# A change to a kernel

A Trainium2 kernel in raw Bass. Each change is traced through the code before it is run; then its result is given, and at the end why.

## The inputs

From the reference program:

~~~python
D_MODEL = 1024
BATCH = 1
SEQ = 1024
DEPTH = 1
DEC_BATCH = 8
DEC_SEQ = 8
PAST_LEN = 8192
PAGE_SIZE = 128
HEAD_DIM = 64
N_HEADS_A = D_MODEL // 128
WIDTH_A = N_HEADS_A * HEAD_DIM
WIDTH_B = D_MODEL - WIDTH_A
MIX_WIDTH = WIDTH_A + WIDTH_B
DILATED_BRANCHES = ((128, 1), (512, 4), (2048, 16))
WIN_MAX = 2048
CONV_WIDTH = 31
D_FF = 2816
N_MEM = 256
N_HEADS_X = 4
HEAD_DIM_X = D_MODEL // N_HEADS_X
EPS = 1e-6
kernel_name = 'hybrid_dilated_conformer_decoder_step'
_drawn_inputs = setup_inputs
def setup_inputs(seed: int = 0) -> dict:
    key = jax.random.key(seed)
    ks = iter(jax.random.split(key, 48))
    nrm = lambda shape, scale: jax.random.normal(next(ks), shape, jnp.float32) * scale
    gain = lambda shape: 1.0 + nrm(shape, 0.02)
    w_buf = min(WIN_MAX, PAST_LEN)
    L = DEPTH
    return {
        'x_prompt': nrm((BATCH, SEQ, D_MODEL), 1.0),
        'x_sample': nrm((DEC_BATCH, DEC_SEQ, D_MODEL), 1.0),
        'mem_prompt': nrm((BATCH, N_MEM, D_MODEL), 1.0),
        'cache_win_k': nrm((L, DEC_BATCH, w_buf, N_HEADS_A, HEAD_DIM), 1.0),
        'cache_win_v': nrm((L, DEC_BATCH, w_buf, N_HEADS_A, HEAD_DIM), 1.0),
        'cache_conv': nrm((L, DEC_BATCH, CONV_WIDTH - 1, WIDTH_B), 0.5),
        'cache_mem_k': nrm((L, DEC_BATCH, N_MEM, N_HEADS_X, HEAD_DIM_X), 1.0),
        'cache_mem_v': nrm((L, DEC_BATCH, N_MEM, N_HEADS_X, HEAD_DIM_X), 1.0),
        'ffn1_norm': gain((L, D_MODEL)),
        'ffn1_gate': nrm((L, D_MODEL, D_FF), D_MODEL ** -0.5),
        'ffn1_up': nrm((L, D_MODEL, D_FF), D_MODEL ** -0.5),
        'ffn1_down': nrm((L, D_FF, D_MODEL), D_FF ** -0.5),
        'mix_norm': gain((L, D_MODEL)),
        'w_in': nrm((L, D_MODEL, 3 * WIDTH_A + 2 * WIDTH_B), D_MODEL ** -0.5),
        'conv_w': nrm((L, CONV_WIDTH, WIDTH_B), CONV_WIDTH ** -0.5),
        'conv_b': nrm((L, WIDTH_B), 0.02),
        'conv_ln_g': gain((L, WIDTH_B)),
        'conv_ln_b': nrm((L, WIDTH_B), 0.02),
        'w_out': nrm((L, MIX_WIDTH, D_MODEL), MIX_WIDTH ** -0.5),
        'xattn_norm': gain((L, D_MODEL)),
        'mem_norm': gain((L, D_MODEL)),
        'w_cq': nrm((L, D_MODEL, N_HEADS_X * HEAD_DIM_X), D_MODEL ** -0.5),
        'w_ck': nrm((L, D_MODEL, N_HEADS_X * HEAD_DIM_X), D_MODEL ** -0.5),
        'w_cv': nrm((L, D_MODEL, N_HEADS_X * HEAD_DIM_X), D_MODEL ** -0.5),
        'w_co': nrm((L, N_HEADS_X * HEAD_DIM_X, D_MODEL), (N_HEADS_X * HEAD_DIM_X) ** -0.5),
        'ffn2_norm': gain((L, D_MODEL)),
        'ffn2_gate': nrm((L, D_MODEL, D_FF), D_MODEL ** -0.5),
        'ffn2_up': nrm((L, D_MODEL, D_FF), D_MODEL ** -0.5),
        'ffn2_down': nrm((L, D_FF, D_MODEL), D_FF ** -0.5),
        'final_norm': gain((D_MODEL,)),
    }
def setup_inputs(seed=0):
    import zlib
    import numpy as np
    out = dict(_drawn_inputs(seed))
    spreads = {}
    factors = {'ffn1_norm': 6.81,
     'mix_norm': 2.694,
     'conv_b': 3.682,
     'conv_ln_g': 50.52,
     'conv_ln_b': 59.304,
     'xattn_norm': 23.089,
     'mem_norm': 8.644,
     'ffn2_norm': 26.368,
     'final_norm': 25.104,
     'cache_win_k': 2.756,
     'cache_win_v': 3.339}
    for name, (base, spread) in spreads.items():
        noise = np.random.default_rng([zlib.crc32(name.encode()), seed]).standard_normal(out[name].shape)
        drawn = base * np.exp(spread * noise) if base else spread * noise
        out[name] = __import__('jax').numpy.asarray(drawn.astype(out[name].dtype))
    for name, factor in factors.items():
        out[name] = (out[name] * factor).astype(out[name].dtype)
    return out
~~~

## The kernel

This version passes the check below. Parts that the changes do not touch are left out, as marked.

~~~python
from collections import defaultdict
from contextlib import ExitStack
import concourse.bass as bass
import numpy as np
from concourse import mybir
F32 = mybir.dt.float32
F32R = mybir.dt.float32r
ALU = mybir.AluOpType
ACT = mybir.ActivationFunctionType
AX = mybir.AxisListType
P = 128
D = 1024
KT = D // P
SEQ, NB, TS = 1024, 8, 8
TSAMP = NB * TS
T = SEQ + TSAMP
# ... lines 17 to 23 left out
CONVW = 31
PAD = CONVW - 1
NMEM, HX, HDX = 256, 4, 256
# ... lines 27 to 33 left out
QT = SEQ // P
MT = NMEM // P
# ... lines 36 to 77 left out
def decoder_layer(nc, I, O):
    ctx = ExitStack()
    def sem(name):
        return ctx.enter_context(nc.semaphore(name))
    def alloc(stack, name, shape, dt=F32):
        return stack.enter_context(nc.sbuf_tensor(name, shape, dt))
    z = nc.dram_tensor("z_scratch", (20 * P, T), F32).ap()
    zx = nc.dram_tensor("zx_scratch", (KT * P, T), F32).ap()
    mix = nc.dram_tensor("mix_scratch", (KT * P, T), F32).ap()
# ... lines 87 to 89 left out
    raw = alloc(ctx, "raw", [P, 2, KT, P])
    wh = alloc(ctx, "wh", [P, SLOTS - 1, KT, P], F32R)
# ... lines 92 to 105 left out
    with ExitStack() as g:
# ... lines 107 to 130 left out
        with ExitStack() as f:
# ... lines 132 to 134 left out
            small = alloc(f, "small", [60, P])
            taps_in = alloc(f, "taps_in", [CONVW, WA])
            diag = alloc(f, "diag", [P, QT + 1, P])
            tstat = alloc(f, "tstat", [P, 3, MT + QT + 1])
            xlast = alloc(f, "xlast", [TSAMP, D])
# ... lines 140 to 145 stand in the diff
            xk = alloc(f, "xk", [P, 2, 2, NMEM])
            xv = alloc(f, "xv", [P, 2, 2, HDX])
        with ExitStack() as f:
            mixin = alloc(f, "mixin", [P, NC, KT, 384])
        with ExitStack() as f:
            Us = alloc(f, "Us", [P, CT, NB, PAD + TS])
            U = alloc(f, "U", [P, CT, T])
# ... lines 153 to 232 left out
    raw_full = [sem("raw_full0"), sem("raw_full1")]
    w_hi = sem("w_hi")
    w_split = sem("w_split")
    unit_done = sem("unit_done")
# ... lines 237 to 239 left out
    W = {n: I[n].rearrange("o (k p) n -> p (o k) n", p=P) for n in
# ... lines 241 to 243 left out
    UNIT = {}
    u = 0
    for n, k in plan:
        UNIT[n] = u
        u += k
    COL = UNIT
    def unit_hi(w):
        return wh[:, w] if w < SLOTS - 1 else wh3[:]
    def unit_lo(w):
        return wl[:, w] if w < SLOTS - 1 else wl3[:]
# ... lines 254 to 257 left out
    def quadrant(q):
        return raw[:, q // 2, 4 * (q % 2):4 * (q % 2) + 4, :]
# ... lines 260 to 268 left out
    S = {n: Sems(n) for n in ("st", "mk", "conv", "pa", "sa", "xa", "xs")}
    def of_norm(nc_, split=True):
        return {"sq": KT * nc_, "summed": KT * nc_, "var": nc_, "std": nc_, "rstd": nc_,
                "t": KT * nc_ * split, "hi": KT * nc_ * split, "h": KT * nc_}
    def of_proj(n, stored):
        return {"part": 2 * n, "free": 3 * n} | {f"st{w}": 8 * stored for w in range(2)}
    MIX = [["in0", "gate", "down", "var"], ["in1", "up"], ["in2", "sg"]]
    of_split = {"hi": NC * KT, "h": NC * KT} | {n: 16 for names in MIX for n in names}
    NP, NS, ND = 12, 18, 4
    REST = FG - 1
    of_ffn = {f"in{q}": 16 * (2 + 1 + 3 * REST) for q in range(4)} | {
        "whi": NP + NS * REST, "lo": NP + NS * REST, "mix": 8 * REST, "gate": 12, "pp": 28 * REST, "up": 12 * REST,
        "part": 12 * REST, "sg": 6 + 8 * REST, "prod": 6 + 8 * REST, "hhi": 6 + 8 * REST, "hid": 6 + 8 * REST,
# ... lines 282 to 289 stand in the diff
                    ("n2", of_norm(NC) | {"var": NC * (KT - 2), "summed": NC}), ("f2", of_ffn), ("fin", {})):
        S[n] = Sems("g", shared, base)
        for name, v in adds.items():
            base[name] += v
    S["ys"] = Sems("st", S["st"].made, {n: MT + QT + 1 for n in ("ssq", "var", "std", "inv")})
    block = ctx.enter_context(nc.Block())
# ... lines 296 to 380 left out
    def tokens_of(m):
        if m < MT:
            return kvtok[:, m, :]
        return xtok[:, m - MT, :] if m < MT + QT else xlast[:]
# ... lines 385 to 388 left out
    def arrive(eng):
        eng.drain().then_inc(phase_end, 1)
    def barrier(eng, n):
        eng.drain().then_inc(phase_end, 1)
        eng.wait_ge(phase_end, 3 * n)
    @block.sync
    def _(sp):
        def load_unit(parity, split_needed, src, dst=None):
            sp.wait_ge(w_split, split_needed)
            sp.dma_start(raw[:, parity] if dst is None else dst, src).then_inc(raw_full[parity], 16)
        def ffn_loads(name, s):
            pair, down = (W[f"{name}_gate"], W[f"{name}_up"]), DOWN[f"{name}_down"]
            def load(q, src):
                sp.dma_start(quadrant(q), src).then_inc(s[f"in{q}"], 16)
            def load_pair(w, q, col):
                load(q, pair[w][:, 4 * (q % 2):4 * (q % 2) + 4, bass.ds(col + q // 2 * P, P)])
            def load_down(q, row):
                sp.dma_start(quadrant(q).rearrange("p k n -> p (k n)"),
# ... lines 407 to 413 stand in the diff
                load_pair(1, q, 0)
            for q in (0, 1, 2, 3):
                sp.wait_ge(s["lo"], lo + 4 + q + 1)
                load_down(q, 0)
            def rest(i):
                row = i * (2 * P) + 2 * P
                for n, q in enumerate((0, 2, 1, 3)):
                    sp.wait_ge(s["lo"], i * NS + (lo + NP - ND + n + 1))
                    load_pair(0, q, row)
                for w in range(2):
                    for q, need in ((2, 5), (3, 6), (0, 0), (1, 7)):
                        if need:
                            sp.wait_ge(s["lo"], i * NS + (lo + NP + 7 * w + need))
                        else:
                            sp.wait_ge(s["mix"], i * 8 + (mix_ + 4 * w + 4))
# ... lines 429 to 432 left out
            with sp.Fori(0, REST) as i:
                rest(i)
        def first_loads(name):
            for j in range(SLOTS):
                load_unit(j % 2, UNIT[name] + j + 1, W[name][:, :, j * P:(j + 1) * P])
        def col_loads(name, first=0):
            u0, n = UNIT[name] + first, dict(plan)[name] - first
            with sp.Fori(0, n // 4) as i:
                for j in range(4):
                    load_unit(j % 2, i * 4 + (u0 + j + 1), W[name][:, :, bass.ds(i * (4 * P) + (first + j) * P, P)])
        def in_loads():
            u0 = UNIT["w_in"]
            with sp.Fori(0, CT // 2) as i:
                for j in range(4):
                    load_unit(j % 2, i * 4 + (u0 + j + 1),
                              W["w_in"][:, :, bass.ds(i * (2 * P) + (3 * CT + j // 2 + CT * (j % 2)) * P, P)])
            with sp.Fori(0, 3 * CT // 4) as i:
                for j in range(4):
                    load_unit(j % 2, i * 4 + (u0 + 2 * CT + j + 1), W["w_in"][:, :, bass.ds(i * (4 * P) + j * P, P)])
        def load_mix(s, src, c, n):
            c0 = CHUNKS[c][0]
            kn = KT // len(MIX[c])
            for q, name in enumerate(MIX[c]):
                sp.dma_start(mixin[:, c, q * kn:(q + 1) * kn, 0:n], src[q * kn * P:(q + 1) * kn * P, c0:c0 + n]
                             .rearrange("(k p) t -> p k t", p=P)).then_inc(s[name], 16)
        L = S["load"]
        def load_tile(m):
            n, t = tile_rows(m), m - MT
# ... lines 461 to 478 stand in the diff
            sp.dma_start(small[c0:c0 + n, :], v).then_inc(L["small"], 16)
        sp.dma_start(taps_in[:], I["conv_w"].rearrange("o t c -> (o t) c")).then_inc(L["small"], 16)
        for u in range(4, 16):
            load_kv(u)
        N1 = S["f1"]
# ... lines 484 to 486 left out
        sp.wait_ge(N1["lo"], N1.base["lo"] + NP + NS * REST)
# ... lines 488 to 496 left out
        sp.wait_ge(unit_done, SLOTS + COL["w_out"])
# ... lines 498 to 546 left out
        M = S["so"]
# ... lines 548 to 565 left out
        sp.wait_ge(M["h"], M.base["h"] + NC * KT)
# ... lines 567 to 611 left out
        M = S["sc"]
        sp.wait_ge(Y["o_full"], 2)
        for c in range(NC):
            load_mix(M, mixx, c, CHUNKS[c][1] if c < NC - 1 else SEQ - CHUNKS[c][0])
        col_loads("w_co", SLOTS)
        N2 = S["f2"]
        ffn_loads("ffn2", N2)
        sp.wait_ge(N2["pp"], N2.base["pp"] + 28 + 28 * REST)
        sp.dma_start(gain[:], I["final_norm"].unsqueeze(0).to_broadcast([P, D])
                     ).then_inc(S["fin"]["small"], 16)
        F = S["fin"]
        yp = OUT["y_prompt"].rearrange("b t d -> (b t) d")
        for t in range(QT + 1):
            n = P if t < QT else TSAMP
            sp.wait_ge(F["tok"], F.base["tok"] + 2 * (t + 1))
# ... lines 627 to 629 left out
    @block.gpsimd
    def _(pool):
        pool.memset(ident[:], 0.0).then_inc(setup_done, 1)
        pool.memset(ones[:], 1.0).then_inc(setup_done, 1)
        pool.memset(eps, EPS).then_inc(setup_done, 1)
        pool.wait_ge(setup_done, 1)
# ... lines 636 to 649 stand in the diff
                pool.tensor_copy(ring_hi(r), quadrant(q)).then_inc(s["whi"], 1)
                pool.wait_ge(s["whi"], n)
                pool.tensor_tensor(ring_lo(r), quadrant(q), ring_hi(r).bitcast(F32), ALU.subtract).then_inc(s["lo"], 1)
            for n in range(NP):
                q = n % 4 if n < 8 else (0, 2, 1, 3)[n - 8]
                pool.wait_ge(s[f"in{q}"], s.base[f"in{q}"] + 16 * (n // 4 + 1))
                if n < RING:
                    pool.wait_ge(unit_done, UNIT[name] + n // 2 + 1)
                else:
                    pool.wait_ge(s["gate"], s.base["gate"] + {6: 5, 7: 5, 8: 6, 9: 6, 10: 11, 11: 11}[n])
                cut(q, n % RING, lo + n + 1)
            def rest(i):
                def slot_free(n):
# ... lines 663 to 665 left out
                    elif n < RING:
# ... lines 667 to 675 left out
                def add(w, j, out, a, b, op):
                    pool.tensor_tensor(out, a, b, op).then_inc(s["mix"], 1)
                    pool.wait_ge(s["mix"], i * 8 + (mix_ + 4 * w + j + 1))
                for w in range(2):
# ... lines 680 to 687 left out
                    add(w, 1, quadrant(0), quadrant(3), quadrant(0), ALU.subtract)
# ... lines 689 to 694 left out
                    add(w, 3, quadrant(1), quadrant(1), quadrant(0), ALU.subtract)
# ... lines 696 to 699 left out
            with pool.Fori(0, REST) as i:
                rest(i)
        def col_split(name, n, first=0, hi_here=True):
            u0, c0 = UNIT[name] + first, COL[name] + first
            with pool.Fori(0, n // 4) as i:
                for j in range(4):
                    if name == "w_in":
                        N1 = S["f1"]
                        if j == 0:
# ... lines 709 to 716 stand in the diff
                for p in range(2):
                    pool.wait_ge(A[f"in{p}"], i * 64 + 64)
                    pool.wait_ge(S["conv"]["ug"], CT)
                    pool.sem_inc(met, 1)
                    pool.tensor_copy(qs[:, p].rearrange("c (t r j) -> c t r j", r=DIL, j=FAR),
                                     qT[:, p].rearrange("c (t j r) -> c t r j", r=DIL, j=FAR)).then_inc(A["sorted"], 1)
                    for src, dst in ((kTp, kc), (vT, vc)):
# ... lines 724 to 727 left out
                            pool.sem_inc(met, 1)
                        pool.tensor_copy(dst[:, p].rearrange("c (r s) -> c r s", r=DIL),
                                         src[:, p].rearrange("c (s r) -> c r s", r=DIL)).then_inc(A["sorted"], 1)
        for name, n in plan:
            if name == "w_out":
# ... lines 733 to 739 stand in the diff
        pe.sem_inc(unit_done, SLOTS)
        pe.sem_inc(S["f1"]["pp"], 28)
        pe.sem_inc(S["pa"]["s_full"], WN)
        pe.sem_inc(S["sa"]["s_full"], 2)
        pe.wait_ge(setup_done, 4)
# ... lines 745 to 754 left out
        def ffn(s, sn, beside_last=None):
            lo, sg, hid, res = s.base["lo"], s.base["sg"], s.base["hid"], s.base["res"]
# ... lines 757 to 761 left out
            def plain(w, c, f):
                c0, n = CHUNKS[c]
                j = 6 * w + 2 * c + f
                if c == 0:
                    pe.wait_ge(s["lo"], lo + 4 * w + 2 * f + 2)
                if 4 <= j < 10:
                    pe.wait_ge(s["sg"], sg + j - 3)
# ... lines 769 to 777 left out
            def down(it, lo_need, hid_need, bank, by_rows, beside=None):
                for j in range(NC * KT):
# ... lines 780 to 784 left out
                    if d % 4 == 0 and c == 0:
                        pe.wait_ge(s["lo"], lo_need(d // 4))
# ... lines 787 to 798 left out
            def halved(i, beside=None):
                pp, cp, ad = s.base["pp"] + 28, s.base["up"], s.base["part"]
                for w in range(2):
                    one, two, three_ = ((0, 2, 4), (6, 4, 2))[w]
                    for m in range(7):
                        n = 7 * w + m
                        pe.wait_ge(s["lo"], i * NS + (lo + NP + n + 1))
# ... lines 806 to 861 left out
        def proj(name, s, nunits, chunks, ah, al, h_need, beside_last=None):
            u0 = UNIT[name]
            nc_ = len(chunks)
            def four(i, beside=None):
                for w in range(4):
                    pe.wait_ge(w_split, i * 4 + (u0 + w + 3))
                    for c, (c0, n) in enumerate(chunks):
# ... lines 869 to 876 left out
                        mm.then_inc(s["part"] if c < nc_ - 1 else unit_done, 1)
# ... lines 878 to 886 left out
        def out_proj(name, s, sn):
            u0 = UNIT[name]
# ... lines 889 to 895 left out
            for w in range(KT):
                pe.wait_ge(w_split, u0 + w + 3)
                for c, (c0, n) in enumerate(CHUNKS):
# ... lines 899 to 908 left out
                    mm.then_inc(s["part"] if c < NC - 1 else unit_done, 1)
            for c in range(1, NC):
                row_sum(c)
        def query_proj(s):
            u0 = UNIT["w_cq"]
            with pe.Fori(0, KT // 4) as i:
                for c, (c0, n) in enumerate(CHUNKS):
                    for w in range(4):
                        if c == 0:
                            pe.wait_ge(w_split, i * 4 + (u0 + w + 3))
# ... lines 919 to 924 left out
                        mm.then_inc(s["part"] if c < NC - 1 else unit_done, 1)
        L, Z, C, M = S["load"], S["st"], S["conv"], S["mk"]
        def mem_turn():
            for m in range(MT):
                pe.wait_ge(Z["scaled"], m + 1)
                for k in range(KT):
                    mm = pe.transpose(ps[:, k // 2, (k % 2) * NMEM + m * P:(k % 2) * NMEM + (m + 1) * P],
                                      kvtok[:, m, k * P:(k + 1) * P], ident[:])
            mm.then_inc(Z["mt"], 1)
        def x_turn(t):
            n, m = tile_rows(MT + t), MT + t
            pe.wait_ge(L[f"in{group_of(m)}"], 48)
            for h in range(2):
                if t >= 1:
                    pe.wait_ge(L["xin_free"], L.base["xin_free"] + 2 * t + h - 1)
                for k in range(4):
                    kk = 4 * h + k
                    mm = pe.transpose(ps[:, 4 + h, k * P:k * P + n], tokens_of(m)[:, kk * P:(kk + 1) * P],
                                      ident[0:n, 0:n])
                mm.then_inc(L["xt"], 1)
        def spread(t):
            n, c = tile_rows(MT + t), t // 3
            pe.wait_ge(Z["diag"], t + 1)
            if t == 0:
                pe.wait_ge(L["vecs"], L.base["vecs"] + 2)
            if c == 2:
                pe.wait_ge(S["n1"]["t"], S["n1"].base["t"] + KT)
            pe.matmul(ps[:, rs_bank(c), t % 3 * P:t % 3 * P + n], ones[0:n, :], diag[0:n, t, 0:n], start=True,
                      stop=True).then_inc(Z["spread"], 1)
        def kv_unit(u):
            pe.wait_ge(w_split, u + 3)
            if u == 0:
                pe.wait_ge(Z["mlo"], KT)
            if u >= 4:
                pe.wait_ge(M["kv_free"], u - 3)
            for k in range(KT):
                mm = three(ps[:, u % 4, 0:NMEM], unit_hi(u % 4)[:, k], unit_lo(u % 4)[:, k], mh[:, k], ml[:, k], k == 0,
                           k == KT - 1)
            mm.then_inc(unit_done, 1)
        def kv_tokens(j):
            src = (kvT, vvT)[j]
            pe.wait_ge(M["kv_free"], 8 * (j + 1))
            pe.wait_ge(S["n1"]["t"], S["n1"].base["t"] + NC * KT)
            for g_ in range(4):
                t, h = divmod(g_, 2)
                if 4 * j + g_ >= 2:
                    pe.wait_ge(M["tok"], 4 * j + g_ - 1)
                for k in range(4):
                    mm = pe.transpose(ps[:, 6 + g_ % 2, k * P:(k + 1) * P], src[:, 4 * h + k, t * P:(t + 1) * P],
                                      ident[:])
                mm.then_inc(M["tok_t"], 1)
        def turn_vectors():
            pe.wait_ge(L["small"], L.base["small"] + 16 * 10)
            pe.transpose(ps[:, 7, 0:60], small[:], ident[0:60, 0:60])
            for k in range(CT):
                mm = pe.transpose(ps[:, 7, 64 + k * CONVW:64 + (k + 1) * CONVW], taps_in[:, k * P:(k + 1) * P],
                                  ident[0:CONVW, 0:CONVW])
            mm.then_inc(L["vecs_t"], 1)
        def turn_cache():
            pe.wait_ge(C["cc_in"], 16)
            for k in range(CT):
                for a in range(2):
# ... lines 987 to 1006 stand in the diff
        for u in range(9, 14):
            kv_unit(u)
        kv_tokens(0)
# ... lines 1010 to 1016 stand in the diff
        norm(S["nm"], CHUNKS, sq3)
        pe.wait_ge(C["us"], CT)
        def ln_mean():
            pe.wait_ge(C["tap"], CT * CONVW)
            pe.wait_ge(C["sred"], CT)
# ... lines 1022 to 1356 left out
    def _(act):
        def norm(s, chunks, src, sqt, rst, tbt, hit, split=True):
# ... lines 1359 to 1372 left out
        def ffn(s):
            pg, pp, ad, sg, prod, hhi = (s.base[n] for n in ("gate", "pp", "part", "sg", "prod", "hhi"))
# ... lines 1375 to 1390 left out
            def hi(j):
# ... lines 1392 to 1411 left out
            def halved(i):
# ... lines 1413 to 1416 left out
                def silu_sum(n, f, t):
                    for c in range(2):
                        act.wait_ge(s["part"], i * 12 + (ad + 2 * n + c + 1))
                        act.activation(part(gated, f, t, c), part(gated, f, t, c), ACT.Silu).then_inc(s["sg"], 1)
                def hi_sum(n, f, t, bank):
                    for c in range(2):
                        act.wait_ge(s["prod"], i * 8 + (prod + 6 + 2 * n + c + 1))
                        act.copy(part(hidh, f, t, c), ps[:, bank + c, 0:CW]).then_inc(s["hhi"], 1)
# ... lines 1425 to 1430 left out
                for c in range(2):
                    act.wait_ge(s["pp"], i * 28 + (pp + 12 + c + 1))
                    act.activation(part(gated, 0, 1, c), ps[:, c, 0:CW], ACT.Silu).then_inc(s["sg"], 1)
# ... lines 1434 to 1442 left out
        def store_proj(name, s, stg, nunits, first, dst):
            with act.Fori(0, nunits // 4) as i:
                for w in range(4):
                    act.wait_ge(s[f"st{w % 2}"], s.base[f"st{w % 2}"] + i * 32 + 16 * (w // 2 + 1))
                    for c, (c0, n) in enumerate(CHUNKS):
# ... lines 1448 to 1450 left out
                        else:
                            act.wait_ge(unit_done, i * 4 + (SLOTS + COL[name] + first + w + 1))
# ... lines 1453 to 1458 left out
        def gate_units(s):
            C = S["conv"]
            with act.Fori(0, CT // 2) as i:
                for w in range(4):
                    k = bass.ds(i * 2 + w // 2, 1)
                    for c, (c0, n) in enumerate(CHUNKS):
# ... lines 1465 to 1467 left out
                        else:
                            act.wait_ge(unit_done, i * 4 + (SLOTS + COL["w_in"] + w + 1))
# ... lines 1470 to 1479 left out
        def tap_samples(k):
            C = S["conv"]
# ... lines 1482 to 1492 left out
        def ln_squares():
            C, N = S["conv"], S["ln"]
# ... lines 1495 to 1498 left out
        def ln_roots():
            C, N = S["conv"], S["ln"]
# ... lines 1501 to 1503 left out
        def ln_end():
            C = S["conv"]
# ... lines 1506 to 1513 left out
        def store_units(s):
            for u in range(3 * CT):
                w = u % 4
                act.wait_ge(s[f"st{w % 2}"], s.base[f"st{w % 2}"] + 16 * (u // 2 + 1))
                for c, (c0, n) in enumerate(CHUNKS):
                    if c < NC - 1:
                        act.wait_ge(s["part"], s.base["part"] + 2 * (2 * CT + u) + c + 1)
                    else:
                        act.wait_ge(unit_done, SLOTS + COL["w_in"] + 2 * CT + u + 1)
# ... lines 1523 to 1531 left out
        def split_input(s):
            for c, (c0, n) in enumerate(CHUNKS):
                kn = KT // len(MIX[c])
                for k in range(KT):
# ... lines 1536 to 1540 left out
                    act.copy(hh[:, k, c0:c0 + n], mixin[:, c, k, 0:n]).then_inc(s["hi"], 1)
        def out_norm(s, sn, beside_last=None):
# ... lines 1543 to 1553 left out
            for what, c, k in tail_order():
# ... lines 1555 to 1561 left out
                elif what == "tile":
                    j = c * KT + k
                    act.wait_ge(sn["t"], sn.base["t"] + j + 1)
                    act.copy(hh[:, k, c0:c0 + n], ps[:, 4 + j % 2, 0:n]).then_inc(sn["hi"], 1)
                    if beside_last is not None and c == 1 and k == KT - 1:
                        beside_last()
        def copy_queries(i, c):
            s, (c0, n) = S["nx"], CHUNKS[c]
            for w in range(4):
# ... lines 1571 to 1574 left out
                else:
                    act.wait_ge(unit_done, i * 4 + SLOTS + COL["w_cq"] + w + 1)
# ... lines 1577 to 1588 left out
        L, Z, M, N1 = S["load"], S["st"], S["mk"], S["n1"]
        def squares(m):
            n = tile_rows(m)
            act.wait_ge(L[f"in{group_of(m)}"], 32 if m < MT else 48)
# ... lines 1593 to 1600 left out
        def x_hi(j):
# ... lines 1602 to 1604 left out
            act.copy(hh[:, k, c0:c0 + n], ps[:, scaled_bank(j), 0:n]).then_inc(N1["hi"], 1)
        def kv_out(u):
            act.wait_ge(unit_done, SLOTS + u + 1)
            act.copy((kvT, vvT)[u // 8][:, u % 8, :], ps[:, u % 4, 0:NMEM]).then_inc(M["kv_free"], 1)
            if u == 7:
                act.wait_ge(M["kv_free"], 8)
                act.dma_start(mkT.rearrange("(k p) t -> p k t", p=P), kvT[:]).then_inc(M["mkst"], 16)
        def kv_tokens(j):
            if j == 1:
                act.wait_ge(M["kvst"], 16)
            for g_ in range(4):
                t, h = divmod(g_, 2)
                act.wait_ge(M["tok_t"], 4 * j + g_ + 1)
                act.copy(kvtok[:, t, 512 * h:512 * h + 512], ps[:, 6 + g_ % 2, :]).then_inc(M["tok"], 1)
            act.wait_ge(M["tok"], 4 * j + 4)
            act.dma_start(mem_o["kv"[j]], kvtok[:]).then_inc(M["kvst"], 16)
# ... lines 1621 to 1628 left out
        for m in range(MT):
# ... lines 1630 to 1633 left out
        for t in range(QT + 1):
            squares(MT + t)
            if t >= 1:
                root(MT + t - 1)
# ... lines 1638 to 1641 left out
        root(MT + QT)
        on_diagonal(QT - 1)
        on_diagonal(QT)
        act.wait_ge(L["xt"], L.base["xt"] + 2 * (QT + 1))
        for j in range(NC * KT):
            x_hi(j)
            if j % 2 and j < 20:
                kv_out(4 + j // 2)
        kv_tokens(0)
# ... lines 1651 to 1659 stand in the diff
        gate_units(S["nm"])
        store_units(S["nm"])
        arrive(act)
        C = S["conv"]
        for k in range(CT):
            act.wait_ge(C["ut"], k + 1)
# ... lines 1666 to 1679 left out
        arrive(act)
        act.sem_inc(A["kst"], 32)
        for i in range(H // 4):
# ... lines 1683 to 1703 left out
            def store(p):
                act.wait_ge(A["o_free"], i * WN + (2 + WP * (p + 1)))
                act.dma_start(mix[bass.ds(i * (2 * P) + p * P, P), 0:SEQ], oT[:, p]).then_inc(A[f"ost{p}"], 16)
# ... lines 1707 to 1838 left out
    def _(dve):
        def norm(s, chunks, src, sqt, rst, tbt, gain, hit, lot, split=True):
            def lo(j):
                c, k = divmod(j, KT)
                c0, n = chunks[c]
                dve.wait_ge(s["hi"], s.base["hi"] + j + 1)
                dve.tensor_tensor(lot[:, k, c0:c0 + n], tbt[:, j % 3, 0:n], hit[:, k, c0:c0 + n].bitcast(F32),
                                  ALU.subtract).then_inc(s["h"], 1)
            for what, c, m in norm_order(len(chunks)):
# ... lines 1848 to 1855 left out
                elif what == "tile":
# ... lines 1857 to 1864 left out
                    if split and j >= 1:
                        lo(j - 1)
            if split:
                lo(KT * len(chunks) - 1)
        def ffn(s, sn, beside_last=None):
            pg, pp, cp, ad, sg, prod, hhi, hid, dn = (
                s.base[n] for n in ("gate", "pp", "up", "part", "sg", "prod", "hhi", "hid", "down"))
# ... lines 1872 to 1881 left out
            def low(q, out, a, b):
                cast_wait(q)
                dve.tensor_tensor(out, a, b.bitcast(F32), ALU.subtract).then_inc(s["rstd"], 1)
            def differences(k):
                a = [ps[:, 4 + c, 0:CW] for c in range(2)]
                b = [ps[:, 6 + c, 0:CW] for c in range(2)]
# ... lines 1888 to 1893 stand in the diff
                    at = then(a[c], h22(c), h12(c), ALU.subtract, 0)
                    at = then(a[c], a[c], l22(c), ALU.add, at)
                    dve.wait_ge(s["sq"], at)
                    dve.tensor_tensor(a[c], a[c], l12(c), ALU.subtract).then_inc(s["summed"], 1)
                for c in range(2):
                    cast_wait(6 * k + c)
# ... lines 1900 to 1905 left out
                for c in range(2):
                    cast_wait(6 * k + 2 + c)
                    dve.wait_ge(s["rstd"], s.base["rstd"] + 6 * k + c + 1)
                    at = then(a[c], h21(c), b[c], ALU.subtract, 0)
# ... lines 1910 to 1914 left out
            def last_difference(n):
# ... lines 1916 to 1925 left out
                dve.tensor_tensor(out, out, l11, ALU.subtract).then_inc(s["summed"], 1)
# ... lines 1927 to 1929 left out
            def product(j):
# ... lines 1931 to 1934 left out
                dve.wait_ge(s["sg"], sg + j + 1)
                dve.tensor_tensor(out, out, gated[:, f, c0:c0 + n], ALU.mult).then_inc(s["prod"], 1)
            def lo(j):
                c, f = divmod(j, 2)
                c0, n = CHUNKS[c]
                dve.wait_ge(s["hhi"], hhi + j + 1)
                dve.tensor_tensor(hidl[:, f, c0:c0 + n], ps[:, (6 + j) % 4, 0:n], hidh[:, f, c0:c0 + n].bitcast(F32),
                                  ALU.subtract).then_inc(s["hid"], 1)
# ... lines 1943 to 1978 left out
            def halved(i, beside=None):
# ... lines 1980 to 1987 left out
                def hidden(n, bank, f, t):
                    for c in range(2):
# ... lines 1990 to 1993 left out
                        dve.wait_ge(s["sg"], i * 8 + (sg + 6 + 2 * n + c + 1))
                        dve.sem_inc(met, 1)
                        dve.tensor_tensor(ps[:, bank + c, 0:CW], ps[:, bank + c, 0:CW], part(gated, f, t, c), ALU.mult
                                          ).then_inc(s["prod"], 1)
                    for c in range(2):
                        dve.wait_ge(s["hhi"], i * 8 + (hhi + 6 + 2 * n + c + 1))
                        dve.tensor_tensor(part(hidl, f, t, c), ps[:, bank + c, 0:CW], part(hidh, f, t, c).bitcast(F32),
                                          ALU.subtract).then_inc(s["hid"], 1)
# ... lines 2002 to 2020 left out
        def split_input(s):
            for c, (c0, n) in enumerate(CHUNKS):
                for k in range(KT):
                    dve.wait_ge(s["hi"], s.base["hi"] + c * KT + k + 1)
                    dve.tensor_tensor(hl[:, k, c0:c0 + n], mixin[:, c, k, 0:n], hh[:, k, c0:c0 + n].bitcast(F32),
                                      ALU.subtract).then_inc(s["h"], 1)
        def add_proj(name, s, sn, gain):
            split_input(s)
            arrive(dve)
            def add(j):
# ... lines 2031 to 2034 left out
                else:
                    dve.wait_ge(unit_done, SLOTS + COL[name] + w + 1)
# ... lines 2037 to 2046 left out
            def lo(j):
                c, k = divmod(j, KT)
                c0, n = CHUNKS[c]
                dve.wait_ge(sn["hi"], sn.base["hi"] + j + 1)
                dve.tensor_tensor(hl[:, k, c0:c0 + n], ps[:, 4 + j % 2, 0:n], hh[:, k, c0:c0 + n].bitcast(F32),
                                  ALU.subtract).then_inc(sn["h"], 1)
# ... lines 2053 to 2078 left out
        dve.sem_inc(S["f1"]["res"], 4)
        dve.sem_inc(S["n1"]["free"], 4)
# ... lines 2081 to 2084 left out
        L, Z, C, N1 = S["load"], S["st"], S["conv"], S["n1"]
# ... lines 2086 to 2095 left out
        def x_out(t):
            n = tile_rows(MT + t)
            for h in range(2):
                dve.wait_ge(L["xt"], L.base["xt"] + 2 * t + h + 1)
                dve.tensor_copy(x[:, 4 * h:4 * h + 4, t * P:t * P + n],
                                ps[:, 4 + h, :].rearrange("p (k c) -> p k c", c=P)[:, :, 0:n]
                                ).then_inc(L["xin_free"], 1)
        def x_lo(j):
            c, k = divmod(j, KT)
            c0, n = CHUNKS[c]
            dve.wait_ge(N1["hi"], N1.base["hi"] + j + 1)
            dve.tensor_tensor(hl[:, k, c0:c0 + n], ps[:, scaled_bank(j), 0:n], hh[:, k, c0:c0 + n].bitcast(F32),
                              ALU.subtract).then_inc(N1["h"], 1)
        def x_tile(j):
            c, k = divmod(j, KT)
            c0, n = CHUNKS[c]
            if k == 0:
                dve.wait_ge(Z["spread"], 3 * (c + 1))
                dve.wait_ge(L["xin_free"], L.base["xin_free"] + 6 * (c + 1))
# ... lines 2115 to 2123 left out
        for m in range(MT):
            inverse(m)
            if m == 0:
                dve.wait_ge(S["mk"]["gain"], 16)
# ... lines 2128 to 2130 left out
        for k in range(KT):
            dve.wait_ge(Z["mhi"], k - k % 2 + 2)
            dve.tensor_tensor(ml[:, k, :], ps[:, k // 2, k % 2 * NMEM:(k % 2 + 1) * NMEM], mh[:, k, :].bitcast(F32),
                              ALU.subtract).then_inc(Z["mlo"], 1)
        for t in range(QT + 1):
            if t:
                x_out(t)
            variance(MT + t)
            if t >= 1:
                inverse(MT + t - 1)
            if t == 5:
                dve.wait_ge(L["vecs_t"], L.base["vecs_t"] + 1)
                dve.tensor_copy(vecs[:, 0:60], ps[:, 7, 0:60]).then_inc(L["vecs"], 1)
                dve.tensor_copy(taps[:], ps[:, 7, 64:64 + CT * CONVW].rearrange("p (k t) -> p k t", t=CONVW)
                                ).then_inc(L["vecs"], 1)
        inverse(MT + QT)
        dve.wait_ge(L["vecs"], L.base["vecs"] + 2)
# ... lines 2148 to 2156 stand in the diff
        for k in range(CT):
            dve.tensor_copy(Us[:, k, :, 0:PAD], ps[:, k // 2, (k % 2) * 240:(k % 2) * 240 + 240]
                            .rearrange("p (b t) -> p b t", t=PAD)).then_inc(C["us"], 1)
        dve.memset(U[:, :, 0:PAD], 0.0).then_inc(C["us"], 1)
        norm(S["nm"], CHUNKS, x, sq3, rs3, tb3, G_MIX, hh, hl)
        dve.wait_ge(C["us"], CT + 1)
# ... lines 2163 to 2167 left out
        for what, k, t in conv_order():
            if what == "sum":
                sum_samples(k)
            elif what == "glu":
# ... lines 2172 to 2177 left out
            else:
                bank = 4 + 2 * (k % 2)
                acc = ps[:, bank:bank + 2, :].rearrange("p b c -> p (b c)")
                src, dst, w = U[:, k, t:t + SEQ], acc if t < CONVW - 1 else ya[:, k, 0:SEQ], taps[:, k, t:t + 1]
# ... lines 2182 to 2190 left out
        for c, (c0, n) in enumerate(CHUNKS):
# ... lines 2192 to 2203 left out
        for c, (c0, n) in enumerate(CHUNKS):
# ... lines 2205 to 2207 left out
        for c, (c0, n) in enumerate(CHUNKS):
# ... lines 2209 to 2219 left out
        dve.wait_ge(unit_done, SLOTS + COL["w_out"])
# ... lines 2221 to 2274 left out
        for i in range(NB // SQ):
# ... lines 2276 to 2290 left out
            def swap(dst, src, need):
                for half in range(2):
                    dve.tensor_copy(sstat[64 * half:64 * half + 64, dst:dst + 1],
                                    sstat[64 - 64 * half:128 - 64 * half, src:src + 1]).then_inc(B["mx"], 1)
# ... lines 2295 to 2313 left out
            def output(q):
                dve.wait_ge(B["ot"], i * SQ + (q + 1))
                for hf in range(2):
                    rows_ = slice(64 * hf, 64 * hf + 64)
                    src = ps[rows_, 7, 0:CT * 80].rearrange("p (k c) -> p k c", c=80)[:, :, hf * TS:(hf + 1) * TS]
# ... lines 2319 to 2400 left out
        for i in range(2):
# ... lines 2402 to 2423 left out
            for h in range(HX):
                src = ps[:, 6 + h // 2, (h % 2) * 2 * P:(h % 2 + 1) * 2 * P].rearrange("p (k b c) -> p k b c", k=2, b=4)
# ... lines 2426 to 2482 left out
~~~

## The check

Each version is built for the chip and then run in the instruction-level simulator with its race detector on. The run must end, and the outputs must be finite and agree with the reference within bounds. A version can fail by a data race, a semaphore race, a deadlock, NaN or inf, wrong values, a read of memory that it has not written, or a refusal by the build. The simulator fills memory that was never written with NaN and refuses most reads of bytes that still belong to an earlier tile. The race detector takes semaphore waits and drains, with what follows from them, as order. Queue order serves between TensorE's matmuls and transposes, except in the row-tile case below; on another engine it does not order a compute instruction's write after an earlier compute instruction's read, whatever the distance. It also counts as data races, when nothing orders them, two engines on one PSUM bank and 32-partition quadrant, reads included; two matmuls from different row tiles of one tiling mode into one bank and quadrant; and two Pool instructions in which different Q7 cores both read or both write the same 16 partitions, the cores being counted from each operand's start partition. A wait on an engine's compute instruction covers its earlier compute instructions. Most reads of SBUF or PSUM bytes last written under another tensor's name are refused, padding included.

## Change 1, to the kernel above

~~~diff
--- before.py
+++ after.py
@@ -140,6 +140,7 @@
             vvT = alloc(f, "vvT", [P, KT, NMEM])
             kvT = alloc(f, "kvT", [P, KT, NMEM])
             kvtok = alloc(f, "kvtok", [P, 2, D])
+            raw_far = alloc(f, "raw_far", [P, 2, KT, P])
         with ExitStack() as f:
             stage = alloc(f, "stage", [P, 4, T])
             xq = [alloc(f, "xq0", [P, 2, SEQ])]
@@ -282,8 +283,9 @@
         "down": NC * KT * FG, "res": NC * KT * FG, "sq": 48, "summed": 32, "var": 32, "rstd": 32}
     of_tiles = {"t": NC * KT, "hi": NC * KT, "h": NC * KT}
     QUEUES = ("st0", "st1", "in3", "xt")
+    KV_FULL = ("sg", "mix", "hhi", "prod")
     shared, base = {}, defaultdict(int)
-    for n, adds in (("load", {"in0": 32, "in1": 48, "in2": 48, "in3": 48, "small": 160, "xt": 2 * (QT + 1)}), ("n1", of_tiles), ("f1", of_ffn),
+    for n, adds in (("load", {"sg": 64, "mix": 64, "hhi": 64, "prod": 64, "in0": 32, "in1": 48, "in2": 48, "in3": 48, "small": 160, "xt": 2 * (QT + 1)}), ("n1", of_tiles), ("f1", of_ffn),
                     ("nm", of_norm(NC) | of_proj(20, 12)), ("ln", {"sq": CT * NC, "summed": NC, "var": NC, "std": NC, "rstd": NC}),
                     ("so", of_split | of_proj(8, 0)),
                     ("nx", of_norm(NC) | {"var": NC * (KT - 2), "summed": NC} | of_proj(8, 8) | {n: 32 for n in QUEUES}), ("sc", of_split | of_proj(8, 0) | {"in3": 16}),
@@ -407,7 +409,7 @@
                              down[bass.ds(row + q // 2 * P, P), q % 2 * 512:q % 2 * 512 + 512]).then_inc(s[f"in{q}"], 16)
             lo, mix_ = s.base["lo"], s.base["mix"]
             for q in range(4):
-                sp.wait_ge(w_split, UNIT[name] + q // 2 + 1)
+                sp.wait_ge(w_split, UNIT[name] + q // 2 + (1 if name == "ffn2" else -1))
                 load_pair(0, q, 0)
             for q in range(4):
                 sp.wait_ge(s["lo"], lo + q + 1)
@@ -461,18 +463,23 @@
             src = mem_tok[m * P:m * P + n, :] if m < MT else x_tok[t * P:t * P + n, :] if t < QT else xs_tok
             sp.dma_start(tokens_of(m), src).then_inc(L[f"in{group_of(m)}"], 16)
         def load_kv(u):
-            load_unit(u % 2, u + 1, W[("w_ck", "w_cv")[u // 8]][:, :, u % 8 * P:(u % 8 + 1) * P])
+            if u >= 4:
+                sp.wait_ge(w_split, u - 1)
+            sp.dma_start(raw[:, u % 4] if u % 4 < 2 else raw_far[:, u % 4 - 2],
+                         W[("w_ck", "w_cv")[u // 8]][:, :, u % 8 * P:(u % 8 + 1) * P]).then_inc(L[KV_FULL[u % 4]], 16)
         for m in range(MT):
             load_tile(m)
+        load_kv(0)
         sp.dma_start(mem_gain[:], I["mem_norm"].to_broadcast([P, D])).then_inc(S["mk"]["gain"], 16)
         load_tile(MT)
-        load_kv(0)
+        load_kv(1)
         load_tile(MT + 1)
-        load_kv(1)
-        for t in range(2, QT + 1):
+        load_tile(MT + 2)
+        load_kv(2)
+        load_tile(MT + 3)
+        load_kv(3)
+        for t in range(4, QT + 1):
             load_tile(MT + t)
-            if t in (5, 7):
-                load_kv(t // 2)
         for name, c0, n in rows:
             v = I[name]
             v = v.rearrange("(k p) -> k p", p=P) if name == "final_norm" else v.rearrange("o (k p) -> (o k) p", p=P)
@@ -636,14 +643,14 @@
         pool.affine_select(out=ident[:], in_=ident[:], compare_op=ALU.not_equal, fill=1.0, base=0,
                            pattern=[[-1, P]], channel_multiplier=1).then_inc(setup_done, 1)
         pool.sem_inc(w_split, 2)
-        def split(parity, full, m, hi, lo, slot_sem, slot_need, hi_here=True):
-            pool.wait_ge(raw_full[parity], full)
+        def split(src, filled, full, m, hi, lo, slot_sem, slot_need, hi_here=True):
+            pool.wait_ge(filled, full)
             pool.wait_ge(slot_sem, slot_need)
             pool.sem_inc(met, 1)
             if hi_here:
-                pool.tensor_copy(hi, raw[:, parity]).then_inc(w_hi, 1)
+                pool.tensor_copy(hi, src).then_inc(w_hi, 1)
             pool.wait_ge(w_hi, m + 1)
-            pool.tensor_tensor(lo, raw[:, parity], hi.bitcast(F32), ALU.subtract).then_inc(w_split, 1)
+            pool.tensor_tensor(lo, src, hi.bitcast(F32), ALU.subtract).then_inc(w_split, 1)
         def ffn_split(name, s):
             lo, mix_, pp, dn = s.base["lo"], s.base["mix"], s.base["pp"] + 28, s.base["down"]
             def cut(q, r, n):
@@ -709,8 +716,14 @@
                             pool.wait_ge(N1["pp"], N1.base["pp"] + 28 + 28 * REST)
                         else:
                             pool.wait_ge(N1["down"], N1.base["down"] + NC * KT * FG - (12 if j == 1 else 0))
-                    split(j % 2, i * 32 + 16 * ((u0 + j) // 2 + 1), i * 4 + (u0 + j), unit_hi(j), unit_lo(j),
-                          unit_done, i * 4 + (c0 + j + 1), hi_here)
+                    split(raw[:, j % 2], raw_full[j % 2], i * 32 + 16 * ((u0 - 16 + j) // 2 + 1), i * 4 + (u0 + j),
+                          unit_hi(j), unit_lo(j), unit_done, i * 4 + (c0 + j + 1), hi_here)
+        def memory_split():
+            L = S["load"]
+            with pool.Fori(0, 4) as i:
+                for j in range(4):
+                    split(raw[:, j] if j < 2 else raw_far[:, j - 2], L[KV_FULL[j]], i * 16 + 16, i * 4 + j,
+                          unit_hi(j), unit_lo(j), unit_done, i * 4 + (j + 1))
         def sort_classes():
             A = S["pa"]
             for i in range(H // 4):
@@ -733,7 +746,9 @@
                 sort_classes()
             if name.startswith("ffn"):
                 ffn_split(name, S[{"ffn1": "f1", "ffn2": "f2"}[name]])
-            else:
+            elif name == "w_ck":
+                memory_split()
+            elif name != "w_cv":
                 col_split(name, n)
     @block.tensor
     def _(pe):
@@ -987,20 +1002,21 @@
                     mm = pe.transpose(ps[:, k // 2, ((k % 2) * 2 + a) * 120:((k % 2) * 2 + a) * 120 + 120],
                                       cc_in[:, a, k * P:(k + 1) * P], ident[0:120, 0:120])
             mm.then_inc(C["cct"], 1)
+        mem_turn()
         x_turn(0)
-        mem_turn()
-        for t in range(1, QT + 1):
+        x_turn(1)
+        for t in range(2, QT + 1):
+            if t != 7:
+                kv_unit(t - 2 if t < 7 else 5)
             x_turn(t)
-            if t % 2 == 0:
-                kv_unit(t // 2 - 1)
             if t == 5:
                 turn_vectors()
         for t in range(3):
             spread(t)
-        kv_unit(4)
+        kv_unit(6)
         for t in range(3, 6):
             spread(t)
-        for u in range(5, 9):
+        for u in range(7, 9):
             kv_unit(u)
         for t in range(6, QT + 1):
             spread(t)
@@ -1010,7 +1026,7 @@
         for u in range(14, 16):
             kv_unit(u)
         kv_tokens(1)
-        barrier(pe, 1)
+        arrive(pe)
         ffn(S["f1"], S["n1"])
         barrier(pe, 2)
         turn_cache()
@@ -1651,9 +1667,8 @@
         for u in range(14, 16):
             kv_out(u)
         kv_tokens(1)
-        barrier(act, 1)
+        arrive(act)
         act.wait_ge(M["mkst"], 16)
-        act.wait_ge(M["kvst"], 32)
         ffn(S["f1"])
         barrier(act, 2)
         norm(S["nm"], CHUNKS, x, sq3, rs3, tb3, hh)
@@ -1888,6 +1903,8 @@
                 h11, l11, h12, l12 = (lambda c, x=x, t=t: part(x, k, t, c).bitcast(F32) for t in range(2) for x in (hh, hl))
                 h21, l21, h22, l22 = (lambda c, x=x, t=t: part(x, k + 4, t, c).bitcast(F32)
                                       for t in range(2) for x in (hh, hl))
+                if k == 2:
+                    dve.wait_ge(S["mk"]["kvst"], 32)
                 for c in range(2):
                     if k:
                         dve.wait_ge(s["rstd"], s.base["rstd"] + 6 * k - 2 + c + 1)
@@ -2148,9 +2165,9 @@
         for j in range(NC * KT):
             x_tile(j)
         x_lo(NC * KT - 1)
-        barrier(dve, 1)
+        arrive(dve)
         dve.wait_ge(S["mk"]["mkst"], 16)
-        dve.wait_ge(S["mk"]["kvst"], 32)
+        dve.wait_ge(S["mk"]["tok"], 8)
         ffn(S["f1"], S["n1"])
         barrier(dve, 2)
         dve.wait_ge(C["cct"], 1)
~~~

### Trace

1. The diff in order.
- Adds `raw_far` [P,2,KT,P] fp32, 8 KiB per partition, after `kvtok` in the first-phase scope.
- Adds `KV_FULL` and 64 each for sg, mix, hhi, prod in the "load" counts, so later bases rise by 64.
- The ffn1 first loads wait on `w_split` with -1 in place of +1.
- `load_kv` uses four raw slots, four semaphores, and loads in another order.
- `split` takes its source and semaphore. `col_split` subtracts 16 from u0 in the `raw_full` count. `memory_split` is new.
- PE runs `mem_turn` before `x_turn(0)`, and kv units 0 to 5 among the x turns.
- Barrier 1 becomes `arrive` on three engines. Act drops `kvst` 32, DVE swaps it for `tok` 8, and DVE waits `kvst` 32 at k == 2 in `differences`.

2. Raw slots. Unit u is loaded into `raw[:, u % 4]` or `raw_far[:, u % 4 - 2]`. Pool adds 2 to `w_split` first, so value v means v-2 splits.
- u=4 waits 3: one split, unit 0, the slot's last reader.
- u=9 waits 8: six splits, through unit 5.
- u=15 waits 14: twelve splits, through unit 11.
Each reload follows the subtraction that last read the slot. Units 0 to 3 touch slots with no earlier user.

3. Filled counts. For slot j the loads raise its semaphore to 16, 32, 48, 64; Pool waits `i * 16 + 16`, that is 16 at i=0 and 64 at i=3. The next load on that semaphore is issued only after Pool's split, so two DMAs never share one in flight. The skill's DMA page warns of exactly that sharing. Pool's `w_hi` need, `m + 1` with m = 4i+j, runs 1 to 16. Slot need `i * 4 + (j + 1)` is 5 for unit 4, and PE preset 4, so unit 0's matmuls are done.

4. Can an ffn1 sg/mix/hhi/prod increment meet a kv wait, or the reverse? Base 64 goes into f1. Act's first Silu follows PE's gate, which follows PE's unit 15, which follows Pool's split of unit 15 and so all four final counts. Pool's own mix adds follow its own kv waits. Waits at 64+n need all 64 plus the f1 producer. The printed f1 waits use `s.base`, as in `sg + j - 3` and `mix_ + 4 * w + 4`.

5. `raw_full`. `load_unit` first runs for `w_in` now. UNIT["w_in"] is 16 if the ffn adds no units, which `UNIT[name] + n // 2 + 1` = 17 = 4+13 supports (slot 0's last unit is 12). Then j=0,1 wait 16, j=2,3 wait 32, next trip 48: one load per parity each. Later names keep the same offset of 16 units. No skipped parity increment remains.

6. ffn1 first loads: q=0,1 wait 16+0-1 = 15, thirteen splits, through unit 12, the last in `raw[:,0]`. q=2,3 wait 16, fourteen splits, through unit 13, the last in `raw[:,1]`. Units 14 and 15 stand in `raw_far`. The arithmetic is exact. Do these earlier loads disturb waits on L["in*"]? Split 12 needs unit 8 finished, PE is then past every `x_turn`, and unit 8 needed `kv_out(4)`, after act's `squares` loop. Those waits are past.

7. PE order and a deadlock? Unit 0 now precedes `x_turn(2)`, and needs `mlo` 8: DVE does those before its t loop. Unit 3 comes before `x_turn(5)`. Unit 4 precedes `x_turn(6)` and waits `kv_free` 1; unit 5 precedes `x_turn(8)` and waits 2. Act's `kv_out(0..3)` stand in left-out lines 1638 to 1641, at the end of its t loop by position. Four calls in increasing t up to 8 put `kv_out(0)` at t ≤ 5 and `kv_out(1)` at t ≤ 6. Act at t needs `root(MT+t-1)`, so DVE's `x_out(t-1)`, so `x_turn(t-1)`: at most x_turn(5), already issued. Placed in the loop, no cycle arises.

8. After the loop unit 6 waits `kv_free` 3 and unit 7 waits 4, from outs of units 2 and 3, already computed. Unit 8 waits 5, from `kv_out(4)` after `x_hi(1)`, which needs three spreads, already issued. It flows on as before.

9. `mem_turn` first. It waits `scaled` 1 and 2 from DVE. If `x_out(0)` stood before the scaling, DVE would wait `xt` from an `x_turn(0)` now behind `mem_turn`. The call is left out: 2115 to 2123 hold the rest of `x_tile` and probably the variances, 2128 to 2130 the scaling and room for one line. After the scaling it is harmless. The printed lines do not decide it; nothing shown makes a cycle.

10. PSUM. Memory transposes use banks 0 to 3, x turns 4 and 5, vectors 7, kv units u % 4. Unit 0 overwrites bank 0 only after `mlo` 8, whose DVE reads follow act's `mhi`, so units 1 to 3 are covered too. Units 4 up wait for the `kv_out` of unit u-4.

11. Barrier 1 gone. PE enters ffn1 having waited `kv_free` 16 (banks 0 to 3) but only `tok` 6, so act may still read 6 and 7. ffn1's first products use banks j % 4, by `(6 + j) % 4` in `lo`. DVE's differences write banks 4 to 7: `tok` 8 covers act's reads of 6 and 7, and `arrive(dve)` drains its own `x_lo` reads of 4 and 5. PE's wait for hh/hl is in left-out lines, though `sn` is passed for it. Barrier 2 waits 6, and three engines give two each, so it still needs everyone. Act's `kv_tokens` and DVE's `x_lo` remain ordered with later uses through hid and summed.

12. Reused SBUF. `tok` 8 implies PE's last transposes of `vvT` and, through unit 15, all Pool reads of `raw_far`. Act has `unit_done` for unit 15 and `tok_t` 8. `kvT`'s store is covered by `mkst` on both. Only `kvtok` stays live, read by the second store. DVE waits 32 at k == 2, and act's casts of k ≥ 2 follow DVE's sums. Whether the k=0,1 outputs, or `gated` which act writes early, lie over `kvtok` depends on left-out lines. `raw_far` comes after `kvtok` and moves nothing before it.

13. Operands: Pool reads fp32 SBUF, writes float32r as before. The 8 KiB growth cannot be totalled.

14. Weighing. Every printed count closes. The riskiest new access is an ffn1 write over `kvtok` while its store runs, closed for k ≥ 2 by `dve.wait_ge(S["mk"]["kvst"], 32)` and otherwise resting on an unseen layout; next comes the place of `x_out(0)`. The forecast is a pass, with a data race as the likeliest alternative.

Verdict before the run: it passes the check (chance of passing: 75 in 100).

### Result

The version passed the check. It also gave the right result on a Trainium2 chip.

## Why change 1 passed

A near version failed with a data race:

~~~text
RaceCondition: Single-core race (core 0)
READ(wh) without proper synchronization with prior op WRITE(wh) which is Pool instruction #46, but this READ is only synchronized with Pool instructions through #44.
Prior Instruction I-810 :  PL TensorCopy wait:S[unit_done]>=17 out=[dt.float32r@wh_set:[[3072, 128], [1, 512]]] in=[dt.float32@raw_set:[[2048, 128], [1, 512]]]  update:S[g_whi]++1
Current Instruction I-812 :  PL TensorTensor wait:S[g_whi]>=1 out=[dt.float32r@wl_set:[[3072, 128], [1, 512]]] in=[dt.float32@raw_set:[[2048, 128], [1, 512]], dt.float32@wh_set:[[3072, 128], [1, 512]]] op=AluOpType.subtract  update:S[g_lo]++1
~~~

From that version to this one:

~~~diff
--- before.py
+++ after.py
@@ -284,7 +284,7 @@
     of_tiles = {"t": NC * KT, "hi": NC * KT, "h": NC * KT}
     QUEUES = ("st0", "st1", "in3", "xt")
-    KV_FULL = ("whi", "mix", "hhi", "prod")
+    KV_FULL = ("sg", "mix", "hhi", "prod")
     shared, base = {}, defaultdict(int)
-    for n, adds in (("load", {"whi": 64, "mix": 64, "hhi": 64, "prod": 64, "in0": 32, "in1": 48, "in2": 48, "in3": 48, "small": 160, "xt": 2 * (QT + 1)}), ("n1", of_tiles), ("f1", of_ffn),
+    for n, adds in (("load", {"sg": 64, "mix": 64, "hhi": 64, "prod": 64, "in0": 32, "in1": 48, "in2": 48, "in3": 48, "small": 160, "xt": 2 * (QT + 1)}), ("n1", of_tiles), ("f1", of_ffn),
                     ("nm", of_norm(NC) | of_proj(20, 12)), ("ln", {"sq": CT * NC, "summed": NC, "var": NC, "std": NC, "rstd": NC}),
                     ("so", of_split | of_proj(8, 0)),
~~~

The easiest place to break is the reuse of g semaphores for the memory weight loads. Each load adds 16, so after four loads a name in `KV_FULL` stands at 64 before ffn1. That is safe only if every ffn1 wait on the name counts from its own base. The printed waits on the four chosen names do: `s["sg"], sg + j - 3`, `s["mix"], i * 8 + (mix_ + 4 * w + j + 1)`, and those with `hhi` and `prod`, all taken from `s.base`. The line `KV_FULL = ("sg", "mix", "hhi", "prod")` keeps it right.

The near version put "whi" first. In `cut`, Pool waits `pool.wait_ge(s["whi"], n)` with n passed as `lo + n + 1`, so the high-part semaphore is counted from the base of `lo`. That base is 0, and the message shows `wait:S[g_whi]>=1`. The semaphore already held 64, so the TensorTensor I-812 could read `wh` before the TensorCopy I-810 had written it; the detector names this pair, with `unit_done>=17` marking ffn1's first cut. In this version `whi` and `lo` start ffn1 level, so the wait needs the copy. The rule comes from the code and the message: Pool's queue order did not count as order.

The trace in hindsight. The forecast was right. Step 4 decided it: it asked whether the 64 left by the loads could meet an ffn1 wait, and closed it with `s.base`. It did not mention that the wait on `whi` in `cut` is counted from `lo`, which is why the choice of names matters.



Step 7 rested on left-out lines for `kv_out(0..3)`, step 9 for the place of `x_out(0)`, step 11 for PE's wait on hh and hl, step 12 for the layout over `kvtok`. The pass settles these doubts for the simulator: no deadlock, and no race on `kvtok`. The chip run adds a right result but no proof of order.

To carry over. When DMA completions are moved onto a semaphore that a later phase reuses, check that each later wait on it adds that semaphore's own base; a wait that borrows a sibling's count is met early once the semaphore's own base is above the sibling's.
